# A change to a kernel

A Trainium2 kernel in raw Bass. Each change is traced through the code before it is run; then its result is given, and at the end why.

## The inputs

From the reference program:

~~~python
D_MODEL = 1024
BATCH = 1
SEQ = 256
DEPTH = 2
HEAD_DIM = 64
RET_HEADS = 4
RET_DK = 64
RET_DV = 128
DIL_HEADS = 4
SB_HEADS = 4
MIX_WIDTH = RET_HEADS * RET_DV + DIL_HEADS * HEAD_DIM + SB_HEADS * HEAD_DIM
IN_SIZES = (RET_HEADS * RET_DK, RET_HEADS * RET_DK, RET_HEADS * RET_DV, RET_HEADS * RET_DV,
            DIL_HEADS * HEAD_DIM, DIL_HEADS * HEAD_DIM, DIL_HEADS * HEAD_DIM,
            SB_HEADS * HEAD_DIM, SB_HEADS * HEAD_DIM, SB_HEADS * HEAD_DIM)
IN_WIDTH = sum(IN_SIZES)
D_FF = 2816
BLOCK = 128
RET_CHUNK = 128
WINDOWS = (128, 512, 2048)
DILATIONS = (1, 4, 16)
ROPE_THETA = 10000.0
ALPHA = (2.0 * DEPTH) ** 0.25
BETA = (8.0 * DEPTH) ** -0.25
LN_EPS = 1e-5
GN_EPS = 1e-6
FFN_RES = 0.5
N_MOD = 9
GRID_W = 64
CTX_LEN = 256
N_Q_HEADS = 8
N_KV_HEADS = 2
ATTN_WIDTH = N_Q_HEADS * HEAD_DIM
KV_WIDTH = N_KV_HEADS * HEAD_DIM
Q_BLOCK = 128
POOL_WINDOWS = (2, 4, 8, 16)
N_POOL_GROUPS = 4
POOL_GROUP_DIM = 128
CONV_WIDTH = D_MODEL
CONV_K = 3
def setup_inputs(seed=0):
    out = dict(first_inputs(seed))
    for name, value in second_inputs(seed + 1).items():
        if name != "x":
            out[name + "_2"] = value
    return out
def setup_inputs(seed=0):
    import zlib
    import numpy as np
    out = dict(_drawn_inputs(seed))
    spreads = {}
    factors = {'b_ada': 5.326,
     'ctx_2': 8.0,
     'c_ctx_2': 5.193,
     'b_mod_2': 8.0,
     'q_norm_g_2': 8.0,
     'k_norm_g_2': 8.0,
     'pool_scale_2': 8.0}
    for name, (base, spread) in spreads.items():
        noise = np.random.default_rng([zlib.crc32(name.encode()), seed]).standard_normal(out[name].shape)
        drawn = base * np.exp(spread * noise) if base else spread * noise
        out[name] = __import__('jax').numpy.asarray(drawn.astype(out[name].dtype))
    for name, factor in factors.items():
        out[name] = (out[name] * factor).astype(out[name].dtype)
    return out
~~~

## The kernel

This version passes the check below. Parts that the changes do not touch are left out, as marked.

~~~python
from contextlib import ExitStack
import numpy as np
import concourse.bass as bass
from concourse import mybir
F32 = mybir.dt.float32
R32 = mybir.dt.float32r
ALU = mybir.AluOpType
ACT = mybir.ActivationFunctionType
AX_X = mybir.AxisListType.X
P = 128
S = 256
TT = S // P
# ... lines 13 to 15 left out
TILES = FF // P
STEP = 2 * P
PAIRS = (TILES - 2) // 4
# ... lines 19 to 36 left out
FIRST_JOBS = 2
JOBS_LAYER = 3 * PAIRS
assert FIRST_JOBS + LAYERS * JOBS_LAYER == JOBS
# ... lines 40 to 101 left out
def build(nc, A, out):
    with ExitStack() as ctx:
# ... lines 104 to 283 left out
        STEPS = 2 * PAIRS + 1
        LAYER_FILLS = [STEPS + 1] * 3 + [STEPS] * 3 + [3] + [2] * 5
        fills = [LAYERS * n for n in LAYER_FILLS]
        before = {}
# ... lines 288 to 293 left out
        def slot_landed(phase, s, e=0):
            units = 2 * e + 2 if phase.startswith("moe") else 1
            return 16 * before[phase, s] + 16 * units
        block = ctx.enter_context(nc.Block())
        @block.sync
        def _(sp):
            sp.dma_start(x_tok[:, :, :], A["x"].rearrange("(t p) d -> p t d", p=P)).then_inc(s_x, 16)
            sp.wait_ge(zeroed, 1)
            def mod_chunk(job, c, first=None):
                if first is None or 2 * first + c // 2 > 0:
                    sp.wait_ge(mod_freed[c % 2], 2 * job + c // 2)
                if c == 3:
                    if first != 0:
                        sp.wait_ge(mod_taken, job)
                    sp.dma_start(mod_bias[0:97:32, :], A["mod_b"][ds(job, 1), :].rearrange("a (h n) -> (a h) n", h=4)
                                 ).then_inc(bias_landed, 16)
                src = A["mod_w"][ds(job, 1), 256 * c:256 * c + 256, :]
                sp.dma_start(part(W_mod[:, c % 2, :], 0, 2, D), src.rearrange("a (k p) n -> p (a k) n", p=P)
                             ).then_inc(mod_landed[c % 2], 16)
            for job in range(FIRST_JOBS):
                for c in range(4):
                    mod_chunk(job, c, job)
            sp.wait_ge(cols_landed, 32)
            def step_weights(l, k, parity, j, used, between=lambda: None):
                names = ("ffn1_w_gate", "ffn1_w_up", "ffn1_w_down") if k == 0 else ("ffn2_w_gate", "ffn2_w_up", "ffn2_w_down")
                b = 3 * ((parity + k) % 2)
                sp.wait_ge(lo_gu, used)
                for n in range(2):
                    src = A[names[n]][ds(l, 1), :, ds(j * STEP, STEP)]
                    sp.dma_start(part(W[:, b + n, :], 0, KC, STEP), src.rearrange("a (k p) n -> p (a k) n", p=P)
                                 ).then_inc(landed[b + n], 16)
                between()
                sp.wait_ge(lo_d, used)
                src = A[names[2]][ds(l, 1), ds(j * STEP, STEP), :]
                sp.dma_start(part(W[:, b + 2, :], 0, 2, D), src.rearrange("a (k p) n -> p (a k) n", p=P)
                             ).then_inc(landed[b + 2], 16)
            def ffn_stream(l, k):
                base = 1 + l * (2 * TILES) + k * TILES
                step_weights(l, k, 0, 0, max(base - 2, 1))
                if k == 1:
                    sp.wait_ge(m_pe.s, m_pe.at("out", l))
                with sp.Fori(0, PAIRS) as i:
                    for r in range(2):
                        def chunk(c):
                            mod_chunk(l * JOBS_LAYER + i + (FIRST_JOBS + 2 * PAIRS * k), c)
                        step_weights(l, k, r + 1, i * 2 + (r + 1), base + i * 4 + 2 * r, lambda: chunk(2 * r))
# ... lines 340 to 350 stand in the diff
                        sp.wait_ge(pe_down, l * (2 * TILES) + (1 + TILES))
                    elif s >= 6:
                        last = u - 6 if u < MIX_IN_USES else s
                        sp.wait_ge(m_pe.s, m_pe.at(f"proj{2 * (last // 2) + 1}", l))
                    if u < MIX_IN_USES:
                        g, half = u // 2, u % 2
                        src = A["w_in"][ds(l, 1), 512 * half:512 * half + 512, 512 * g:512 * g + 512]
                        dst = part(W[:, s, :], 0, 4, 512)
                    else:
                        r0 = 256 * (u - MIX_IN_USES)
# ... lines 361 to 366 stand in the diff
                s = MIXIN_S[g]
                if g == 1:
                    sp.wait_ge(lo_gu, 1 + FFN_TILES)
                    sp.wait_ge(lo_d, 1 + FFN_TILES)
                sp.dma_start(part(W[:, s, :], 0, KC, 256),
                             A["w_mix_in"][:, 256 * g:256 * g + 256].rearrange("(k p) n -> p k n", p=P)
                             ).then_inc(landed[s], 16)
            def rows_of(w, s, g):
                sp.dma_start(part(W[:, s, :], 0, 2, D), w[256 * g:256 * g + 256, :].rearrange("(k p) n -> p k n", p=P)
                             ).then_inc(landed[s], 16)
            for g in range(4):
                if g == 3:
                    sp.wait_ge(pe_down, 1 + FFN_TILES)
                rows_of(A["w_mix_out"], MIXOUT_S[g], g)
            def expert_slot(layer, e, s):
                if s < KC:
                    for n, w in enumerate((A["w_exp_gate"], A["w_exp_up"])):
                        sp.dma_start(W[:, s, D * n:D * n + D], w[layer, ds(e, 1), P * s:P * s + P, :]
                                     .rearrange("a p n -> p (a n)")).then_inc(landed[s], 16)
                else:
                    r0 = 256 * (s - KC)
                    sp.dma_start(part(W[:, s, :], 0, 2, D), A["w_exp_down"][layer, ds(e, 1), r0:r0 + 256, :]
                                 .rearrange("a (k p) n -> p (a k) n", p=P)).then_inc(landed[s], 32)
            def slot_use(s):
                return f"k{s}" if s < KC else f"d{s - KC}"
            def expert_stream(layer, first_wait):
                for s in first_wait:
                    sem_, n = first_wait[s]
                    sp.wait_ge(sem_, n)
                    expert_slot(layer, 0, s)
                with sp.Fori(1, EXPERTS) as e:
                    for s in range(SLOTS):
                        sp.wait_ge(e_pe.s, e_pe.at(slot_use(s), e + (EXPERTS * layer - 1)))
                        expert_slot(layer, e, s)
            free = {s: (pe_down, 1 + FFN_TILES) for s in (9, 10, 11)}
            free |= {s: (m2_pe.s, m2_pe.at("p12")) for s in MIXIN_S}
            free |= {s: (m2_pe.s, m2_pe.at("out")) for s in MIXOUT_S}
            expert_stream(0, dict(sorted(free.items(), key=lambda f: f[1][1] if f[1][0] is m2_pe.s else -1)))
            for u in range(12):
                sp.wait_ge(e_pe.s, e_pe.at(slot_use(u), EXPERTS - 1))
                c0 = D * (u % 3) + 256 * (u // 3)
                sp.dma_start(part(W[:, u, :], 0, KC, 256), A["w_conv_in"][:, c0:c0 + 256]
                             .rearrange("(k p) n -> p k n", p=P)).then_inc(landed[u], 16)
            for s in range(4):
                sp.wait_ge(cv_pe.s, cv_pe.at(f"f{2 * (s // 3) + 1}"))
                rows_of(A["w_conv_out"], s, s)
# ... lines 413 to 420 left out
        def _(pool):
# ... lines 422 to 458 left out
            for job in range(FIRST_JOBS):
                set_cond(job, job == 0)
            columns(0, 0, 16 * 2)
            for l in range(LAYERS):
                mix_job = l * JOBS_LAYER + (FIRST_JOBS + PAIRS)
                for k in range(3):
# ... lines 465 to 469 left out
                    if k == 1:
                        for j in range(1, PAIRS):
# ... lines 472 to 500 left out
        def _(pe):
            pe.wait_ge(s_const, 16 * (len(CONSTS) + 1))
            ident = K["ident"]
            def mod_quarter(job, done, c, bank=6, first=False):
                if c == 0:
                    if not first:
                        pe.wait_ge(mod_taken, job)
                    pe.wait_ge(cond_set, done + 1)
                pe.wait_ge(mod_landed[c % 2], job * 32 + 16 * (c // 2 + 1))
                for kk in range(2):
                    for q in range(4):
                        ins = pe.matmul(psum[32 * q:32 * q + 32, bank, 0:256], cond_now[:, 2 * c + kk, :],
                                        part(W_mod[:, c % 2, :], 0, 2, D)[:, kk, 256 * q:256 * q + 256],
                                        start=(c == 0 and kk == 0), stop=(c == 3 and kk == 1), skip_group_check=True)
                ins.then_inc(mod_freed[c % 2], 1)
            def mod_sum(job, bank=6):
                pe.wait_ge(mod_freed[1], job * 2 + 2)
                pe.wait_ge(mod_taken, job)
                for q in range(4):
                    ins = pe.matmul(psum[32 * q:32 * q + 32, bank, 0:256], K["ones"][:, 0:32], mod_acc[:, 256 * q:256 * q + 256],
# ... lines 521 to 546 left out
            def ffn(l, k):
# ... lines 548 to 565 left out
                        for n, (h_, w) in enumerate(((h_hi, d_hi), (h_hi, d_lo), (h_lo, d_hi))):
                            for h in range(2):
                                ins = pe.matmul(psum[:, 2 * tt + h, :], h_[:, t % 2, P * tt:P * tt + P],
                                                w[:, t % 2, 512 * h:512 * h + 512], start=(t == 0 and n == 0),
                                                stop=(t == TILES - 1 and n == 2), skip_group_check=True)
                        if t == TILES - 1 and tt == 0:
                            ins.then_inc(acc_t0, 1)
                    ins.then_inc(pe_down, 1)
                gate_up(0)
                gate_up(1)
                down(0)
                with pe.Fori(0, PAIRS) as i:
                    for t in range(1, 5):
                        gate_up(t + 1, i)
                        if t == 3:
                            mod_sum(l * JOBS_LAYER + i + (FIRST_JOBS + 2 * PAIRS * k))
                        down(t, i)
                down(TILES - 1)
                pe.wait_ge(mod_taken, l * JOBS_LAYER + (FIRST_JOBS + PAIRS + 2 * PAIRS * k))
            def times_rows(src, slots):
                at = []
                for tt in range(TT):
                    for kc in range(KC):
                        if tt == 0 and kc % 2 == 0:
                            at.append(slots(kc // 2))
                        w = part(W[:, at[kc // 2], :], 0, 2, D)
                        for h in range(2):
                            ins = pe.matmul(psum[:, 2 * tt + h, :], src[:, kc, P * tt:P * tt + P],
                                            w[:, kc % 2, 512 * h:512 * h + 512], start=(kc == 0), stop=(kc == KC - 1),
                                            skip_group_check=True)
                    if tt == 0:
                        ins.then_inc(acc_t0, 1)
                return ins
            def mixer(l):
                def slot(u):
                    s = MIX_S[u]
                    n = STEPS // 2 + 2 if s < 3 else MIX_S[:u + 1].count(s)
                    pe.wait_ge(landed[s], (l * LAYER_FILLS[s] + n) * 16)
                    return s
                for g in range(6):
                    for t in range(TT):
                        n = 2 * g + t
                        if n >= 4:
                            pe.wait_ge(m_act.s, m_act.at(f"ev{n - 4}", l))
                        for kc in range(KC):
                            u = 2 * g + kc // 4
# ... lines 612 to 621 stand in the diff
                    if g < 4:
                        pe.wait_ge(m_act.s, m_act.at(f"ev{8 + g}", l))
                    if g == 0:
                        pe.wait_ge(m_dve.s, m_dve.at("rot0", l))
                    if g == 2:
                        pe.wait_ge(m_dve.s, m_dve.at("rot1", l))
                    if g == 4:
                        pe.wait_ge(m_act.s, m_act.at("qk0", l))
                        pe.wait_ge(m_act.s, m_act.at("ev11", l))
                    if g == 5:
                        pe.wait_ge(m_dve.s, m_dve.at("qk1", l))
                    for n, col in enumerate((QCOL[kind], KCOL[kind])):
                        for t in range(TT):
                            ins = pe.transpose(psum[:, 4 + g % 4, S * n + P * t:S * n + P * t + P],
                                               proj[:, t, col + P * hb:col + P * hb + P], ident[:, :])
                    ins.then_inc(m_pe.sig(f"qk{g}"), 1)
                def scores(b):
                    kind, hb = ATT[b]
                    for hh in range(2):
                        q, k_ = qm[:, NH * kind + 2 * hb + hh, :], kT[:, 2 * kind + hb, :]
                        bk = psum[:, 4 + 2 * (b % 2) + hh, :]
                        if kind == DIL:
                            pe.matmul(bk[:, 0:P], q[:, 0:P], k_[:, 0:P], start=True, stop=True)
                            ins = pe.matmul(bk[:, P:3 * P], q[:, P:S], k_[:, :], start=True, stop=True)
                        else:
                            pe.matmul(bk[:, 0:S], k_[:, 0:P], q[:, :], start=True, stop=True)
                            ins = pe.matmul(bk[:, S:3 * P], k_[:, P:S], q[:, P:S], start=True, stop=True)
                    ins.then_inc(m_pe.sig(f"A{b}"), 1)
                def second(b):
                    kind, hb = ATT[b]
                    bk = psum[:, 4 + 2 * (b % 2):6 + 2 * (b % 2), :]
                    if kind == DIL:
                        pe.wait_ge(m_dve.s, m_dve.at(f"p{b}", l))
                        for hh in range(2):
                            for c in range(3):
                                ins = pe.transpose(bk[:, hh, P * c:P * c + P], att[b % 2][:, hh, P * c:P * c + P], ident[:, :])
                    else:
                        pe.wait_ge(m_dve.s, m_dve.at(f"lk{b}", l))
                        for hh in range(2):
                            lk = stb_z[:, hh, :]
                            pe.matmul(bk[:, hh, 0:3 * P], K["later"][:, :], lk, start=True, stop=False, skip_group_check=True)
                            ins = pe.matmul(bk[:, hh, P:S], K["ones"][:, :], lk[:, S:3 * P], start=False, stop=True,
                                            skip_group_check=True)
                    ins.then_inc(m_pe.sig(f"B{b}"), 1)
                def values(b):
                    kind, hb = ATT[b]
                    if kind == DIL:
                        pe.wait_ge(m_act.s, m_act.at(f"PT{b}", l))
                    elif kind == STB:
                        pe.wait_ge(m_dve.s, m_dve.at(f"am{b}", l))
                    else:
                        pe.wait_ge(m_dve.s, m_dve.at(f"r{b}", l))
                    for hh in range(2):
                        h, w = 2 * hb + hh, VW[kind]
                        pT = dil_pT[:, hh, :] if kind == DIL else att[b % 2][:, hh, :]
                        v = proj[:, :, VCOL[kind] + w * h:VCOL[kind] + w * h + w]
                        if kind == RET:
                            o = [psum[:, t, w * h:w * h + w] for t in range(TT)]
                        else:
                            o = [psum[:, 1 + kind, S * t + w * h:S * t + w * h + w] for t in range(TT)]
                        pe.matmul(o[0], pT[:, 0:P], v[:, 0, :], start=True, stop=True)
                        pe.matmul(o[1], pT[:, P:S], v[:, 0, :], start=True, stop=False)
                        ins = pe.matmul(o[1], pT[:, S:3 * P], v[:, 1, :], start=False, stop=True)
                    ins.then_inc(m_pe.sig(f"C{b}"), 1)
                for g in (2, 4):
                    pe.wait_ge(m_act.s, m_act.at(f"qk{g}", l))
                pe.wait_ge(m_dve.s, m_dve.at("qk5", l))
                scores(0)
# ... lines 690 to 697 stand in the diff
                    if b == 2:
                        pe.wait_ge(m_dve.s, m_dve.at("y0", l))
                    if b == 3:
                        pe.wait_ge(m_dve.s, m_dve.at("y1", l))
                    values(b)
                    if b < 4:
                        if ATT[b][0] == STB:
                            pe.wait_ge(m_dve.s, m_dve.at(f"s{b}", l))
                        scores(b + 2)
                turn(y_tok, lambda t: (m_dve.s, m_dve.at("y", l)))
                turned(l * 4 + 2)
                times_rows(uT, lambda u: slot(MIX_IN_USES + u)).then_inc(m_pe.sig("out"), 1)
            for job in range(FIRST_JOBS):
                for c in range(4):
                    mod_quarter(job, job, c, first=job == 0)
            pe.wait_ge(mod_taken, FIRST_JOBS)
            for l in range(LAYERS):
                turn_tiles(6 * l + 1)
                turned(l * 4)
                ffn(l, 0)
                turn_tiles(6 * l + 3)
                turned(l * 4 + 1)
                mixer(l)
                turn_tiles(6 * l + 5)
                turned(l * 4 + 3)
                ffn(l, 1)
            turn(ctx_tok, lambda t: (s_ctx, 16))
            pe.wait_ge(tr_act, 10)
            def in_slot(phase, s):
                pe.wait_ge(landed[s], slot_landed(phase, s))
                return s
            for t in range(TT):
                turn_tile(13 + t, t)
                s = in_slot("in", MIXIN_S[2]) if t == 0 else MIXIN_S[2]
                if t == 0:
                    pe.wait_ge(pn_var, 11)
                for kc in range(KC):
                    ins = pe.matmul(psum[:, t, 0:256], ctx_uT[:, kc, P * t:P * t + P], part(W[:, s, :], 0, KC, 256)[:, kc, :],
                                    start=(kc == 0), stop=(kc == KC - 1))
                ins.then_inc(m2_pe.sig(f"c{t}"), 1)
            turned(9)
            for t in range(TT):
                for b in range(3):
                    if t == 0 and b < 2:
                        pe.wait_ge(m2_act.s, m2_act.at(f"c{b}"))
                    for g in (2 * b, 2 * b + 1)[:1 if b == 2 else 2]:
# ... lines 744 to 905 left out
        def _(act):
            copy = ACT.Identity
            def mod_row(job):
                act.wait_ge(mod_taken, job + 1)
                act.dma_start(mod_rows[ds(job, 1), :].rearrange("a (h n) -> (a h) n", h=4), mod_out[0:97:32, :]
                              ).then_inc(mod_stored, 16)
# ... lines 912 to 942 left out
            def weights(l, k, t, i=0):
                q = (t // 2 + k) % 2
                fill0 = l * LAYER_FILLS[3 * q] + (0, (PAIRS + 2, PAIRS)[q])[k]
                return 3 * q, (fill0 + i + (t // 4 + 1)) * 16
            def high_gate_up(l, k, t, i=0):
                f0 = 1 + l * (2 * TILES) + k * TILES
                b, n = weights(l, k, t, i)
                if t % 2 == 0:
                    act.wait_ge(landed[b], n)
                    act.wait_ge(landed[b + 1], n)
                act.wait_ge(pe_gu, f0 + i * 4 + (t - 1) if t else max(f0 - 1, 1))
                for g in range(2):
                    ins = act.activation(gu_hi[:, t % 2, g, :, :],
                                         part(W[:, b + g, :], 0, KC, STEP)[:, :, P * (t % 2):P * (t % 2) + P], copy)
                ins.then_inc(hi_gu, 1)
            def ffn(l, k, then=None):
                f0 = 1 + l * (2 * TILES) + k * TILES
                def high_down(t, i=0):
                    b, n = weights(l, k, t, i)
                    if t % 2 == 0:
                        act.wait_ge(landed[b + 2], n)
                    act.wait_ge(pe_down, f0 + i * 4 + (t - 1) if t else f0)
                    act.activation(d_hi[:, t % 2, :], part(W[:, b + 2, :], 0, 2, D)[:, t % 2, :], copy
                                   ).then_inc(hi_d, 1)
                def silu(t, i=0):
                    act.wait_ge(pe_gu, f0 + i * 4 + (t + 1))
                    if t >= 1:
                        act.wait_ge(dve_h, f0 + i * 4 + (t - 1))
                    act.activation(silu_g[:, t % 2, :], psum[:, 4 + t % 2, 0:S], ACT.Silu).then_inc(act_silu, 1)
                high_down(0)
                silu(0)
                with act.Fori(0, PAIRS) as i:
                    for t in range(1, 5):
                        high_gate_up(l, k, t + 1, i)
                        high_down(t, i)
                        silu(t, i)
                        if t == 4:
                            mod_row(l * JOBS_LAYER + i + (FIRST_JOBS + 2 * PAIRS * k))
                high_down(TILES - 1)
                if then is not None:
                    high_gate_up(*then, 0)
                silu(TILES - 1)
                if then is not None:
                    high_gate_up(*then, 1)
            def mixer(l):
                for n in range(12):
# ... lines 989 to 995 stand in the diff
                for g in (0, 2, 4):
                    kind, hb = g // 2, g % 2
                    bk = psum[:, 4 + g % 4, :]
                    act.wait_ge(m_pe.s, m_pe.at(f"qk{g}", l))
                    for hh in range(2):
                        rows_ = slice(64 * hh, 64 * hh + 64)
                        act.activation(qm[rows_, NH * kind + 2 * hb + hh, :], bk[rows_, 0:S], copy)
                    act.activation(kT[:, 2 * kind + hb, :], bk[:, S:2 * S], copy).then_inc(m_act.sig(f"qk{g}"), 1)
                def exps(b):
                    act.wait_ge(m_dve.s, m_dve.at(f"max{b}", l))
                    for hh in range(2):
                        for t in range(TT):
                            blk = att[b % 2][:, hh, 0:P] if t == 0 else att[b % 2][:, hh, P:3 * P]
                            ins = act.activation(blk, blk, ACT.Exp, bias=neg_max[:, b // 2, 2 * hh + t:2 * hh + t + 1])
                    ins.then_inc(m_act.sig(f"exp{b}"), 1)
                def logs(b):
                    act.wait_ge(m_dve.s, m_dve.at(f"na{b}", l))
                    act.activation(stb_l, stb_l, ACT.Exp)
                    act.drain()
                    act.activation(stb_l, stb_l, ACT.Ln, bias=K["ones"][:, 0:1]).then_inc(m_act.sig(f"ln{b}"), 1)
                def p_turned(b):
                    act.wait_ge(m_pe.s, m_pe.at(f"B{b}", l))
                    act.activation(dil_pT, psum[:, 4 + 2 * (b % 2):6 + 2 * (b % 2), 0:3 * P], copy
                                   ).then_inc(m_act.sig(f"PT{b}"), 1)
                def stick(b):
                    act.wait_ge(m_dve.s, m_dve.at(f"s{b}", l))
                    act.activation(att[b % 2], att[b % 2], ACT.Exp).then_inc(m_act.sig(f"a{b}"), 1)
                exps(0)
# ... lines 1024 to 1032 stand in the diff
                act.wait_ge(m_dve.s, m_dve.at("gn_var", l))
                act.activation(rstd[:, :], rstd[:, :], ACT.Sqrt).then_inc(m_act.sig("gn_sqrt"), 1)
                turn(l * 4 + 2)
            act.wait_ge(s_const, 16 * (len(CONSTS) + 1))
            act.activation(cvec[:, 1, :, :], cvec[:, 0, :, :], ACT.Sigmoid).then_inc(cond_sig, 1)
            act.wait_ge(zeroed, 3)
            for job in range(FIRST_JOBS):
                mod_row(job)
            for t in range(2):
                high_gate_up(0, 0, t)
            for l in range(LAYERS):
                if l == 0:
                    turn_first(0, 0)
                    turn_tiles(0, 0, split=True)
                else:
                    norm_turn(3, 4, split=True)
                ffn(l, 0)
                norm_turn(3 * l + 1, 4 * l + 1)
                mixer(l)
                for t in range(2):
                    high_gate_up(l, 1, t)
                norm_turn(3 * l + 2, 4 * l + 3, split=True)
                ffn(l, 1, (1, 0) if l == 0 else None)
            act.wait_ge(ctx_cols, 32)
            act.activation(ctx_mod[:, 1, :], ctx_mod[:, 1, :], copy, bias=K["ones"][:, 0:1])
            act.drain()
            for b in range(4):
                if b == 2:
                    root(5, 0)
                act.wait_ge(tr_pe, 4 * 8 + b + 1)
                for q in range(2):
                    kc = 2 * b + q
                    ins = act.activation(ctx_uT[:, kc, :], psum[:, 4 + b, S * q:S * q + S], copy, bias=ctx_mod[:, 0, kc:kc + 1],
                                         scale=ctx_mod[:, 1, kc:kc + 1])
            ins.then_inc(tr_act, 1)
            turn_first(9, 6)
            root(5, 1)
            turn_tiles(9, 6)
            for t in range(TT):
                act.wait_ge(m2_pe.s, m2_pe.at(f"c{t}"))
                act.activation(ctx_kv[:, t, :], psum[:, t, 0:256], copy).then_inc(m2_act.sig(f"c{t}"), 1)
            for t in range(TT):
                for b in range(3):
                    w = 512 if b < 2 else 256
                    act.wait_ge(m2_pe.s, m2_pe.at(f"p{t}{b}"))
                    act.activation(proj2[:, t, 512 * b:512 * b + w], psum[:, 3 * t + b, 0:w], copy
# ... lines 1079 to 1150 left out
        def _(dve):
# ... lines 1152 to 1168 left out
            def mod_row(job, ready, bank=6, first=False):
                dve.wait_ge(*ready)
                dve.wait_ge(bias_landed, job * 16 + 16)
                if not first:
                    dve.wait_ge(mod_stored, job * 16)
                dve.tensor_tensor(mod_out[:, :], psum[:, bank, 0:256], mod_bias[:, :], add).then_inc(mod_taken, 1)
# ... lines 1175 to 1269 left out
            def ffn(l, k, then=None):
# ... lines 1271 to 1285 left out
                    dve.tensor_copy(hi, h_)
                    dve.drain()
                    dve.tensor_tensor(lo, h_, hi.bitcast(F32), sub).then_inc(dve_h, 1)
                low_down(0)
                if s:
                    times_gain(s)
                hidden(0)
                with dve.Fori(0, PAIRS) as i:
                    for t in range(1, 5):
                        low_gate_up(l, k, t + 1, i)
                        low_down(t, i)
                        hidden(t, i)
                        job = l * JOBS_LAYER + i + (FIRST_JOBS + 2 * PAIRS * k)
                        done = l * (2 * PAIRS) + i + PAIRS * k
                        if t < 4:
                            mod_blocks(job, done, 3 * t - 3, min(3 * t, KC))
                        else:
                            mod_row(job, (pe_mod, done + 2))
                low_down(TILES - 1)
                if s:
                    plus_bias(s)
                if then is not None:
                    low_gate_up(*then, 0)
                hidden(TILES - 1)
                if then is not None:
                    low_gate_up(*then, 1)
            def rotate(l, kind, table):
                for t in range(TT):
                    if t:
                        dve.drain()
                    x = proj[:, t, QCOL[kind]:QCOL[kind] + 512]
                    x4, a4, b4 = (part(v, 0, 2 * NH, 2, 32) for v in (x, rope_a, rope_b))
                    c_, s_ = (K["rope1"][:, 2 * table + n, t, :] for n in range(2))
                    dve.tensor_tensor(a4, x4, c_.unsqueeze(1).unsqueeze(1).to_broadcast([P, 2 * NH, 2, 32]), mul)
                    s8 = s_.unsqueeze(1).to_broadcast([P, 2 * NH, 32])
                    for n in range(2):
                        dve.tensor_tensor(b4[:, :, n, :], x4[:, :, 1 - n, :], s8, mul)
                    dve.drain()
                    dve.tensor_tensor(x4[:, :, 0, :], a4[:, :, 0, :], b4[:, :, 0, :], sub)
                    ins = dve.tensor_tensor(x4[:, :, 1, :], a4[:, :, 1, :], b4[:, :, 1, :], add)
                ins.then_inc(m_dve.sig(f"rot{table}"), 1)
            def mixer(l):
                def mixer_row(n):
                    job = l * JOBS_LAYER + (FIRST_JOBS + PAIRS + n)
                    mod_row(job, (mod_freed[1], job * 2 + 2), bank=0)
                for table, (kind, group) in enumerate(((RET, 0), (DIL, 3))):
# ... lines 1332 to 1338 stand in the diff
                    bk = psum[:, 4 + g % 4, :]
                    dve.wait_ge(m_pe.s, m_pe.at(f"qk{g}", l))
                    for hh in range(2):
                        rows_ = slice(64 * hh, 64 * hh + 64)
                        dve.tensor_copy(qm[rows_, NH * kind + 2 * hb + hh, :], bk[rows_, 0:S])
                    dve.tensor_copy(kT[:, 2 * kind + hb, :], bk[:, S:2 * S]).then_inc(m_dve.sig(f"qk{g}"), 1)
                def pair(b):
                    return psum[:, 4 + 2 * (b % 2):6 + 2 * (b % 2), 0:3 * P]
                def both(x, n):
                    return x.unsqueeze(1).to_broadcast([P, 2, n])
                def maxima(b):
                    dve.wait_ge(m_pe.s, m_pe.at(f"A{b}", l))
                    a, closed = att[b % 2], K["closed"]
                    dve.scalar_tensor_tensor(a[:, :, 0:P], pair(b)[:, :, 0:P], HD ** -0.5, both(closed[:, P:S], P), mul, add)
                    dve.scalar_tensor_tensor(a[:, :, P:3 * P], pair(b)[:, :, P:3 * P], HD ** -0.5, both(closed[:, :], S), mul, add)
                    dve.drain()
                    m = part(neg_max[:, b // 2, :], 0, 2, 2)
                    dve.tensor_reduce(m[:, :, 0], a[:, :, 0:P], AX_X, ALU.max, negate=True)
                    dve.tensor_reduce(m[:, :, 1], a[:, :, P:3 * P], AX_X, ALU.max, negate=True).then_inc(m_dve.sig(f"max{b}"), 1)
                def weighted(b):
                    dve.wait_ge(m_act.s, m_act.at(f"exp{b}", l))
                    for hh in range(2):
                        a, d = att[b % 2][:, hh, :], den[:, 4 * (b // 2) + 2 * hh:4 * (b // 2) + 2 * hh + 2]
                        dve.scalar_tensor_tensor(a[:, 0:P], a[:, 0:P], 1.0, K["windows"][:, P:S], mul, mul, accum_out=d[:, 0:1])
                        ins = dve.scalar_tensor_tensor(a[:, P:3 * P], a[:, P:3 * P], 1.0, K["windows"][:, :], mul, mul,
                                                       accum_out=d[:, 1:2])
                    ins.then_inc(m_dve.sig(f"p{b}"), 1)
                def dil_out(b):
                    dve.wait_ge(m_pe.s, m_pe.at(f"C{b}", l))
                    d = den[:, 4 * (b // 2):4 * (b // 2) + 4]
                    dve.reciprocal(d, d)
                    dve.drain()
                    for hh in range(2):
                        for t in range(TT):
                            h = 2 * (b // 2) + hh
                            ins = dve.tensor_scalar(y_tok[:, t, 512 + HD * h:512 + HD * h + HD], psum[:, 2, S * t + HD * h:S * t + HD * h + HD],
                                                    d[:, 2 * hh + t:2 * hh + t + 1], None, mul)
                    ins.then_inc(m_dve.sig(f"y{b}"), 1)
                def neg_abs(b):
                    dve.wait_ge(m_pe.s, m_pe.at(f"A{b}", l))
                    dve.tensor_scalar(stb_z, pair(b), HD ** -0.5, None, mul)
                    dve.drain()
                    dve.scalar_tensor_tensor(stb_l, stb_z, -1.0, stb_z, mul, ALU.min).then_inc(m_dve.sig(f"na{b}"), 1)
                def mask_own(x):
                    dve.tensor_tensor(x[:, :, 0:P], x[:, :, 0:P], both(K["strict"][:, :], P), mul)
                    return dve.tensor_tensor(x[:, :, S:3 * P], x[:, :, S:3 * P], both(K["strict"][:, :], P), mul)
                def keeps(b):
                    dve.wait_ge(m_act.s, m_act.at(f"ln{b}", l))
                    dve.scalar_tensor_tensor(att[b % 2], stb_z, 0.0, stb_l, ALU.min, sub)
                    dve.drain()
                    dve.tensor_tensor(stb_z, att[b % 2], stb_z, sub)
                    dve.drain()
                    mask_own(stb_z).then_inc(m_dve.sig(f"lk{b}"), 1)
                def sticks(b):
                    dve.wait_ge(m_pe.s, m_pe.at(f"B{b}", l))
                    dve.tensor_tensor(att[b % 2], att[b % 2], pair(b), add).then_inc(m_dve.sig(f"s{b}"), 1)
                def stick_mask(b):
                    dve.wait_ge(m_act.s, m_act.at(f"a{b}", l))
                    mask_own(att[b % 2]).then_inc(m_dve.sig(f"am{b}"), 1)
                def stick_out(b):
                    dve.wait_ge(m_pe.s, m_pe.at(f"C{b}", l))
                    c = P * (b // 2)
                    dve.tensor_copy(y_tok[:, :, 768 + c:768 + c + P], part(psum[:, 3, :], 0, TT, S)[:, :, c:c + P]
                                    ).then_inc(m_dve.sig(f"y{b}"), 1)
                def decayed(b):
                    dve.wait_ge(m_pe.s, m_pe.at(f"A{b}", l))
                    h = 2 * ATT[b][1]
                    dve.tensor_tensor(att[b % 2][:, :, 0:S], pair(b)[:, :, 0:S], K["decay"][:, h:h + 2, :], mul)
                    dve.tensor_tensor(att[b % 2][:, :, S:3 * P], pair(b)[:, :, S:3 * P], K["decay"][:, h:h + 2, 0:P], mul
                                      ).then_inc(m_dve.sig(f"r{b}"), 1)
                maxima(0)
                neg_abs(1)
                weighted(0)
# ... lines 1412 to 1423 stand in the diff
                mixer_row(4)
                decayed(4)
                stick_mask(3)
                decayed(5)
                stick_out(3)
                dve.wait_ge(m_pe.s, m_pe.at("C5", l))
                for t in range(TT):
                    for h in range(NH):
                        dve.bn_stats(stats[:, NH * t + h, :], psum[:, t, RDV * h:RDV * h + RDV])
                dve.drain()
                for n in range(2 * NH):
                    dve.bn_aggr(mv[:, n, :], stats[:, n, :])
                dve.drain()
                dve.tensor_scalar(rstd[:, :], mv[:, :, 1], GN_EPS, None, add).then_inc(m_dve.sig("gn_var"), 1)
                dve.wait_ge(m_act.s, m_act.at("gn_sqrt", l))
                dve.reciprocal(rstd[:, :], rstd[:, :])
                dve.drain()
                for t in range(TT):
                    for h in range(NH):
                        n = NH * t + h
                        dve.tensor_scalar(y_tok[:, t, RDV * h:RDV * h + RDV], psum[:, t, RDV * h:RDV * h + RDV],
                                          mv[:, n, 0:1], rstd[:, n:n + 1], sub, mul)
                dve.drain()
                dve.wait_ge(m_act.s, m_act.at("silu_g", l))
                dve.tensor_tensor(y_tok[:, :, 0:512], y_tok[:, :, 0:512], proj[:, :, RG:RG + 512], mul).then_inc(m_dve.sig("y"), 1)
                turn(l * 4 + 2)
            for sem_ in (hi_gu, hi_d, lo_gu, lo_d, pe_gu, pe_down, act_silu, dve_h, tr_act, tr_dve, pe_mod):
                dve.engine_nop().then_inc(sem_, 1)
            dve.wait_ge(s_x, 16)
            dve.engine_nop().then_inc(pn_x, 2)
            dve.wait_ge(cond_sig, 1)
            dve.tensor_tensor(cvec[:, 0, :, :], cvec[:, 0, :, :], cvec[:, 1, :, :], mul)
            dve.drain()
            for n, (a, b) in enumerate(((0, MOD2), (MOD2, CTX_ROW), (CTX_ROW, JOBS))):
                dve.tensor_copy(cond[:, a:b, :], cvec[:, 0, n, :].unsqueeze(1).to_broadcast([P, b - a, KC]))
            dve.engine_nop().then_inc(cond_made, 1)
            for job in range(FIRST_JOBS):
                mod_row(job, (mod_freed[1], 2 * job + 2), first=job == 0)
            columns(0)
            for t in range(2):
                low_gate_up(0, 0, t)
            for l in range(LAYERS):
                s = 3 * l
                turn_tiles(4 * l, split=True)
                ffn(l, 0)
                columns(s + 1, (tr_act, 4 * l + 2))
# ... lines 1470 to 1676 left out
~~~

## The check

Each version is built for the chip and then run in the instruction-level simulator with its race detector on. The run must end, and the outputs must be finite and agree with the reference within bounds. A version can fail by a data race, a semaphore race, a deadlock, NaN or inf, wrong values, a read of memory that it has not written, or a refusal by the build. The simulator fills memory that was never written with NaN and refuses most reads of bytes that still belong to an earlier tile. The race detector takes semaphore waits and drains, with what follows from them, as order. Queue order serves between TensorE's matmuls and transposes, except in the row-tile case below; on another engine it does not order a compute instruction's write after an earlier compute instruction's read, whatever the distance. It also counts as data races, when nothing orders them, two engines on one PSUM bank and 32-partition quadrant, reads included; two matmuls from different row tiles of one tiling mode into one bank and quadrant; and two Pool instructions in which different Q7 cores both read or both write the same 16 partitions, the cores being counted from each operand's start partition. A wait on an engine's compute instruction covers its earlier compute instructions. Most reads of SBUF or PSUM bytes last written under another tensor's name are refused, padding included.

## Change 1, to the kernel above

~~~diff
--- before.py
+++ after.py
@@ -340,11 +340,13 @@
                         chunk(2 * r + 1)
             for l in range(LAYERS):
                 ffn_stream(l, 0)
+                def mix_chunk(n):
+                    mod_chunk(l * JOBS_LAYER + (FIRST_JOBS + PAIRS + n // 4), n % 4)
                 for u in range(MIX_USES):
                     s = MIX_S[u]
-                    if u >= 6:
-                        for c in (2 * (u % 2), 2 * (u % 2) + 1):
-                            mod_chunk(l * JOBS_LAYER + (FIRST_JOBS + PAIRS + (u - 6) // 2), c)
+                    if 6 <= u < 11:
+                        for c in (2 * (u - 6), 2 * (u - 6) + 1):
+                            mix_chunk(c)
                     if u < 2:
                         sp.wait_ge(pn_x, l * 6 + 2)
                     elif u < 6:
@@ -361,6 +363,8 @@
                         src = A["w_out"][ds(l, 1), r0:r0 + 256, :]
                         dst = part(W[:, s, :], 0, 2, D)
                     sp.dma_start(dst, src.rearrange("a (k p) n -> p (a k) n", p=P)).then_inc(landed[s], 16)
+                for c in range(10, 4 * PAIRS):
+                    mix_chunk(c)
                 ffn_stream(l, 1)
             sp.wait_ge(m_pe.s, m_pe.at("out", LAYERS - 1))
             for g in (2, 0, 1, 3, 4):
@@ -612,10 +616,10 @@
                             s = slot(u) if kc % 4 == 0 else MIX_S[u]
                             ins = pe.matmul(psum[:, 4 + n % 4, :], uT[:, kc, P * t:P * t + P],
                                             part(W[:, s, :], 0, 4, 512)[:, kc % 4, :], start=(kc == 0), stop=(kc == KC - 1))
-                            if kc == 3 and 1 <= g <= 3:
+                            if kc == 3 and 1 <= g <= 2:
                                 mod_quarter(l * JOBS_LAYER + (FIRST_JOBS + PAIRS + g - 1), l * PAIRS + (FIRST_JOBS + g - 1), 2 * t, bank=0)
                         ins.then_inc(m_pe.sig(f"proj{n}"), 1)
-                        if 1 <= g <= 3:
+                        if 1 <= g <= 2:
                             mod_quarter(l * JOBS_LAYER + (FIRST_JOBS + PAIRS + g - 1), l * PAIRS + (FIRST_JOBS + g - 1), 2 * t + 1, bank=0)
                 for g in range(6):
                     kind, hb = g // 2, g % 2
@@ -690,8 +694,8 @@
                 scores(1)
                 for b in range(6):
                     if b < 4:
-                        for c in (2 * (b % 2), 2 * (b % 2) + 1):
-                            mod_quarter(l * JOBS_LAYER + (FIRST_JOBS + PAIRS + 3 + b // 2), l * PAIRS + (FIRST_JOBS + 3 + b // 2), c, bank=0)
+                        for c in range(3 * b, 3 * b + 3):
+                            mod_quarter(l * JOBS_LAYER + (FIRST_JOBS + PAIRS + 2 + c // 4), l * PAIRS + (FIRST_JOBS + 2 + c // 4), c % 4, bank=0)
                         second(b)
                     if b == 4:
                         pe.wait_ge(mod_taken, l * JOBS_LAYER + (FIRST_JOBS + 2 * PAIRS))
@@ -989,7 +993,7 @@
                     act.wait_ge(m_pe.s, m_pe.at(f"proj{n}", l))
                     act.activation(proj[:, n % 2, 512 * (n // 2):512 * (n // 2) + 512], psum[:, 4 + n % 4, :], copy
                                    ).then_inc(m_act.sig(f"ev{n}"), 1)
-                    if n % 2 and 1 < n < 8:
+                    if n in (3, 5):
                         mod_row(l * JOBS_LAYER + (FIRST_JOBS + PAIRS + n // 2 - 1))
                 act.drain()
                 act.activation(proj[:, :, RG:RG + 512], proj[:, :, RG:RG + 512], ACT.Silu).then_inc(m_act.sig("silu_g"), 1)
@@ -1024,9 +1028,10 @@
                 logs(1)
                 p_turned(0)
                 exps(2)
+                mod_row(l * JOBS_LAYER + (FIRST_JOBS + PAIRS + 2))
                 stick(1)
+                p_turned(2)
                 mod_row(l * JOBS_LAYER + (FIRST_JOBS + PAIRS + 3))
-                p_turned(2)
                 logs(3)
                 stick(3)
                 mod_row(l * JOBS_LAYER + (FIRST_JOBS + PAIRS + 4))
@@ -1332,7 +1337,7 @@
                     dve.drain()
                     dve.wait_ge(m_act.s, m_act.at(f"ev{2 * group + 1}", l))
                     rotate(l, kind, table)
-                    for n in ((0, 1), (2,))[table]:
+                    for n in ((0, 1), ())[table]:
                         mixer_row(n)
                 for g in (1, 3, 5):
                     kind, hb = g // 2, g % 2
@@ -1412,12 +1417,13 @@
                 keeps(1)
                 maxima(2)
                 dil_out(0)
+                mixer_row(2)
                 sticks(1)
-                mixer_row(3)
                 stick_mask(1)
                 weighted(2)
                 neg_abs(3)
                 stick_out(1)
+                mixer_row(3)
                 keeps(3)
                 dil_out(2)
                 sticks(3)
~~~

### Trace

1. Hunks in order.
- sync: `mod_chunk` calls move. Chunks 0..9 are issued at u=6..10 and chunks 10..19 after the u loop (W_mod, mod_bias, mod_landed, bias_landed).
- tensor, projection: the quarters of mixer job 2 leave g=3.
- tensor, attention: b=0..3 now run three quarters each instead of two (PSUM bank 0, cond_now).
- scalar: `mod_row` 2 moves from after ev7 to after `exps(2)`, and `mod_row` 3 goes behind `p_turned(2)`.
- vector: `mixer_row(2)` leaves the rotate loop and now stands before `sticks(1)`. `mixer_row(3)` moves behind `stick_out(1)`.

2. Counts. PAIRS is (22-2)//4 = 5, so five mixer jobs have 20 chunks. The u range gives 2(u-6), 2(u-6)+1 for u=6..10, which is 0..9. `range(10, 4 * PAIRS)` gives 10..19. PE runs 8 quarters in g=1,2 and `3*b..3*b+2` for b=0..3, 12 more. With base 2, c//4 gives jobs 2,2,2 / 2,3,3 / 3,3,4 / 4,4,4 and c%4 gives 0,1,2 / 3,0,1 / 2,3,0 / 1,2,3. The total is 20, in order, so later `2*job` and `32*job` totals still agree. DVE and ACT each have rows 0..4 once.

3. Does the sync queue block early? Write J for job 0 of the mixer (7 for l=0, 22 for l=1). Chunks 0..7 stand at u=6..9 as before. Chunk 8 waits `mod_freed[0]` ≥ 2(J+2), which is quarter 6, in g=2 t=1 at kc 3. Chunk 9 waits for quarter 7, after proj5. The load of u=10 then waits for proj5. PE needs slots u=10,11 only in g=5, and g=3 needs u=6,7, which are already issued. Nothing circular.

4. Weight loads u=11..15 no longer have chunks between them. Does a load lose an order? u=6..11 keep `m_pe.at(f"proj{...}")`. A later load into slot 6 takes last=6 and waits for proj7, which covers the reads of u=6 (group 3). Loads into slots 0..2 have no wait of their own, but this queue has already waited for `pe_down` ≥ l*44+23 at u<6, after the last down product of the first FFN. The chunk waits were not what protected them.

5. Chunks 10..19 on sync. Chunk 10 (job J+2, c=2) waits for quarter 8. Chunk 11 waits for quarter 9 and `mod_taken` ≥ J+2, rows 0 and 1. Chunk 12 waits for quarter 10, 13 for 11, 14 for 12. Chunk 15 waits for quarter 13 and row 2. Chunks 16 and 17 wait for 14 and 15. Chunk 18 waits for 16, and chunk 19 for 17 and row 3. Each load depends on the quarter two earlier, so W_mod's two halves are never overwritten under a read. mod_bias is rewritten only after the preceding row was taken. `ffn_stream(l, 1)` comes behind chunk 19; its weights are first needed after the mixer.

6. PE at b=0. Quarter 8 (c=0) waits `mod_taken` ≥ J+2. Row 1 on DVE follows rotate 0, quarter 7 and the store of row 0 by ACT at n=3. That is met. Quarter 10 waits for chunk 10, freed by quarter 8. Then `second(0)` waits for p0, `values(0)` for PT0, and `scores(2)` issues.

7. PE at b=1: quarter 11, then quarter 12 with c=0 waits for row 2. Can DVE reach `mixer_row(2)` without `second(1)`? Ahead of it are maxima(0), neg_abs(1), weighted(0), keeps(1), maxima(2) needing A2, and dil_out(0) needing C0. A2 and C0 are both issued in b=0. ln1 and exp0 come from ACT before its moved `mod_row`. Row 2 needs quarter 11, bias chunk 11, and `mod_stored` ≥ 16(J+2), the store of row 1 after ev5. It completes. `sticks(1)`, which needs B1, stands after row 2, so the order is right; placed after it, the row would have closed a cycle.

8. ACT `mod_row` 2 waits for row 2 behind `exps(2)`. exp2 needs max2, posted before row 2 on DVE. Row 2's inputs from ACT include ln1, PT0, exp0 and the store of row 1, all earlier. `stick(1)` follows and waits s1, which DVE posts after row 2. Closed.

9. PE at b=2: quarters 14, 15, then 16 with c=0 waits for row 3, before `second(2)`. DVE ahead of row 3: stick_mask(1) (a1), weighted(2) (exp2), neg_abs(3) (A3, end of b=1), stick_out(1) (C1, b=1). None needs B2. Row 3 needs `mod_stored` ≥ 16(J+3), the store of row 2. ACT issues that before `stick(1)` and before it waits for B2 in `p_turned(2)`. This is the tightest cycle candidate, and it is open.

10. PE at b=3: quarters 17..19, then `second(3)` needs lk3. keeps(3) needs ln3. ACT `logs(3)` follows `p_turned(2)` (B2, b=2) and `mod_row` 3 (row 3 already taken). `sticks(3)` has B3. Row 4 needs quarter 19 and the store of row 3, issued before `logs(3)`. stick_mask(3) precedes the A5 wait. At b=4 PE waits `mod_taken` ≥ l*15+12, all of row 4, before RET values write banks 0 and 1.

11. Bank 0. Quarters use columns 0:256, with each start in its own 32-partition quadrant; the Trainium skill's PSUM page states that a first matmul clears the bank only on the quadrants it writes. Every c=0 quarter waits for the preceding row, so DVE's read never meets the next write. Attention uses banks 4..7, DIL values bank 2, STB values bank 3.

12. mod_out: each row waits for the store of the one before, and each store waits for that row's `mod_taken`. Only one store is in flight, so `mod_stored` cannot be met by a mixture of increments; the same holds for mod_landed per parity.

13. Waits lost with moved blocks. After rotate 1 DVE goes to the qk1 copy, which waits `m_pe` qk1; rotate 1 is still awaited by PE through rot1. ACT's silu of RG keeps `act.drain()`. Between `sticks(1)` and `stick_mask(1)` the order is s1 to a1. keeps(3) overwrites att[1] after stick_out(1)'s C1 wait and reads after ln3. No lost wait carried an order used here.

14. Pool's `set_cond` body and its mixer loop are left out. The printed PE side asks `cond_set` ≥ l*5+5 for job 2, l*5+6 for job 3 and l*5+7 for job 4, the same numbers and order as the removed lines.

15. Weighing: no count differs and no cycle closes. The riskiest access is quarter 16 into bank 0 before `second(2)`. It is closed by `mod_taken` from `mixer_row(3)`, which needs only C1, A3 and the early store of row 2. The change is expected to pass, with residual doubt in the unseen Pool lines.

Verdict before the run: it passes the check (chance of passing: 90 in 100).

### Result

The version passed the check. It also gave the right result on a Trainium2 chip.

## Why change 1 passed

A near version deadlocked:

~~~text
DeadlockException: Deadlock detected!
simulate(): machine quiescent with 41 timeline(s) still parked — deadlock:
  core 0 I-1961: parked on SemWait { wait: SyncWait { sync_type: semaphore, id: 158, ant_name: Some("mixer_dve"), wait_mode: sem_ge_imm, wait_value: Some(13), wait_reg: None }, receive_overhead_ns: 29 }
  core 0 I-228: parked on SemWait { wait: SyncWait { sync_type: semaphore, id: 117, ant_name: Some("mod_freed0"), wait_mode: sem_ge_imm, wait_value: Some(22), wait_reg: None }, receive_overhead_ns: 0 }
[cut]
~~~

From that version to this one:

~~~diff
--- before.py
+++ after.py
@@ -1031,6 +1031,6 @@
                 mod_row(l * JOBS_LAYER + (FIRST_JOBS + PAIRS + 2))
                 stick(1)
+                p_turned(2)
                 mod_row(l * JOBS_LAYER + (FIRST_JOBS + PAIRS + 3))
-                p_turned(2)
                 logs(3)
                 stick(3)
@@ -1420,9 +1420,9 @@
                 mixer_row(2)
                 sticks(1)
-                mixer_row(3)
                 stick_mask(1)
                 weighted(2)
                 neg_abs(3)
                 stick_out(1)
+                mixer_row(3)
                 keeps(3)
                 dil_out(2)
~~~

The place most at risk is `mixer_row(3)` on the vector engine. It waits on `mod_freed[1]` for quarter 15, the second quarter of b=2. PE reaches b=2 only after `values(1)`, which waits for `am1`, the signal of `stick_mask(1)`. So `stick_mask(1)` must come before `mixer_row(3)`; here it does, and `weighted(2)`, `neg_abs(3)` and `stick_out(1)`, which also precede the row, need only exp2, A3 and C1, all reachable without b=2.

The near version put `mixer_row(3)` directly after `sticks(1)`. DVE then waited for quarter 15, and PE waited for `am1` behind it. The message fits. Counting the DVE signals in program order (rot0, rot1, qk1, qk3, qk5, max0, na1, p0, lk1, max2, y0, s1, am1) makes `am1` the 13th, and the only printed wait for it is PE's in `values(1)`, so I-1961 is that wait at layer 0. I-228 waits for `mod_freed0` at 22 = 2*11 + 0, chunk 16 (c=0 of job 11), which quarter 14 of b=2 would free.

The rule comes from the code: each engine's waits stand in its program order, and a cycle through them never ends. The run pins this DVE order. Nothing in the printed waits makes the ACT order around `p_turned(2)` a cycle by itself; that split was not run.

The trace in hindsight. The forecast was right. Step 9 decided it: ahead of row 3 it lists `stick_mask(1)`, `weighted(2)`, `neg_abs(3)` and `stick_out(1)`, finds that none needs B2, and finds row 2's store issued early. Step 7 does the same for row 2 with quarter 11. The recount agrees: 20 chunks, 12 late quarters, quarter 12 behind row 2, quarter 16 behind row 3, and `mod_taken` at l*15+12. One phrase is too narrow: step 15 says that `mixer_row(3)` needs only C1, A3 and the store of row 2, but it also waits for quarter 15, and a1 and exp2 stand ahead of it; the verdict is unaffected. Step 14 left the Pool lines open; the pass settles that the `cond_set` counts are met in the simulator. Step 4 used slot numbers from the unprinted `MIX_S`. The trace did not say that row 3 before `stick_mask(1)` would close a cycle through `am1`.

To carry over. When a step that waits for another engine's later work is moved along an in-order queue, list every signal posted behind it on that queue and check that the awaited work needs none of them; here `am1` had to be posted before the wait for quarter 15.
